# A change to a kernel

A Trainium2 kernel in raw Bass. Each change is traced through the code before it is run; then its result is given, and at the end why.

## The inputs

From the reference program:

~~~python
D_MODEL = 1024
BATCH = 1
SEQ = 256
DEPTH = 1
SSM_HEADS = 16
SSM_HEAD_DIM = 64
SSM_WIDTH = SSM_HEADS * SSM_HEAD_DIM
SSM_GROUPS = 2
SSM_STATE = 128
CONV_WIDTH = 4
CHUNK = 128
CONV_DIM = SSM_WIDTH + 2 * SSM_GROUPS * SSM_STATE
ATT_HEADS = 16
ATT_HEAD_DIM = 64
ATT_WIDTH = ATT_HEADS * ATT_HEAD_DIM
Q_BLOCK = 128
MIX_WIDTH = SSM_WIDTH + ATT_WIDTH
D_FF = 4 * D_MODEL
SPLITS = [SSM_WIDTH,
          SSM_WIDTH + CONV_DIM,
          SSM_WIDTH + CONV_DIM + SSM_HEADS,
          SSM_WIDTH + CONV_DIM + SSM_HEADS + ATT_WIDTH,
          SSM_WIDTH + CONV_DIM + SSM_HEADS + 2 * ATT_WIDTH,
          SSM_WIDTH + CONV_DIM + SSM_HEADS + 3 * ATT_WIDTH]
IN_COLS = SPLITS[-1] + ATT_HEADS
DEEPNORM_ALPHA = (2.0 * DEPTH) ** 0.25
DEEPNORM_BETA = (8.0 * DEPTH) ** -0.25
LN_EPS = 1e-5
RMS_EPS = 1e-5
DEPTH_2 = 2
N_MIXERS = 4
N_MEM = 256
EPS = 1e-6
NEG = -1e30
D_FF_2 = ((8 * D_MODEL // 3 + 255) // 256) * 256
POOL_WINDOWS = (2, 4, 8, 16)
NSA_HEADS = 16
def setup_inputs(seed=0):
    out = dict(first_inputs(seed))
    for name, value in second_inputs(seed + 1).items():
        if name != "x":
            out[name + "_2"] = value
    return out
def setup_inputs(seed=0):
    import zlib
    import numpy as np
    out = dict(_drawn_inputs(seed))
    spreads = {}
    factors = {'b_ada': 3.237,
     'conv_b': 8.0,
     'ssm_norm_w': 3.103,
     'attn_norm_w': 3.121,
     'ln1_b': 5.349,
     'ln2_b': 5.633,
     'ffn1_norm_2': 5.324,
     'mix_norm_2': 3.997,
     'xattn_norm_2': 8.0,
     'mem_norm_2': 8.0,
     'ffn2_norm_2': 6.377,
     'pool_b_2': 3.204,
     'nsa_cmp_pos_2': 2.68,
     'final_norm_2': 2.804}
    for name, (base, spread) in spreads.items():
        noise = np.random.default_rng([zlib.crc32(name.encode()), seed]).standard_normal(out[name].shape)
        drawn = base * np.exp(spread * noise) if base else spread * noise
        out[name] = __import__('jax').numpy.asarray(drawn.astype(out[name].dtype))
    for name, factor in factors.items():
        out[name] = (out[name] * factor).astype(out[name].dtype)
    return out
~~~

## The kernel

This version passes the check below. Parts that the changes do not touch are left out, as marked.

~~~python
from contextlib import ExitStack
import concourse.bass as bass
from concourse import mybir
F32 = mybir.dt.float32
F32R = mybir.dt.float32r
ACT = mybir.ActivationFunctionType
ALU = mybir.AluOpType
AX = mybir.AxisListType
P = 128
S = 256
D = 1024
KC = D // P
# ... lines 13 to 22 left out
RING = 4
SLOT = 2048
AHEAD = 2
# ... lines 26 to 40 left out
STAGES = (_XMEM(0) + [("dtf", 1, 256), ("xbc", 6, SLOT), ("z", 4, SLOT), ("q", 4, SLOT),
# ... lines 42 to 44 left out
          + _FFN(1, 1) + [("nq", 4, SLOT), ("nkc", 1, SLOT), ("nvs", 1, SLOT),
                          ("nvc", 1, SLOT), ("nvw", 1, SLOT), ("nks", 1, SLOT),
                          ("ng", 1, 384), ("nkw", 1, SLOT), ("cmpk", 2, SLOT),
                          ("cmpv", 2, SLOT), ("xk1c", 2, SLOT), ("xv1", 4, SLOT), ("no", 4, SLOT)] + _XATTN(1) + _FFN(1, 2))
MOD_SLOTS, MOD_FIRST, MOD_LATE = 24, 8, 20
_FAMILIES = {
    "att": ([("fox", 32), ("xa0", 8), ("nsw", 64), ("xa1", 8)],
            {k: None for k in ("qk", "l", "p", "tp", "pt", "pv")} | {"o": 4}),
    "res": ([("wout", 1), ("ln1", 1), ("ffout", 1), ("ln2", 1), ("f1out0", 1), ("pool", 1), ("xo0", 1),
             ("f2out0", 1), ("f1out1", 1), ("no", 1), ("xo1", 1), ("f2out1", 1)],
            {"hi": 8, "lo": 8, "sq": 8, "acc": 8, "mean": 1, "root": 1}),
    "norm": ([("wout", 1), ("ffout", 1)],
             {"xsum": 5, "shift": 1, "cent": 8, "sq8": 8, "qsum": 6, "s1": 1, "mu": 1, "s2": 1, "m": 2, "var": 1,
# ... lines 58 to 64 stand in the diff
_ODD = {("wout", "hi"): 0, ("wout", "lo"): 0, ("wout", "sq"): 0,
        ("wout", "acc"): 0, ("wout", "mean"): 0, ("wout", "root"): 0,
        ("ffout", "acc"): 0, ("ffout", "mean"): 0, ("ffout", "root"): 0,
        ("ln1", "sq"): 0, ("ln1", "acc"): 0, ("ln1", "mean"): 0, ("ln1", "root"): 0,
        ("ffout", "hi"): 0, ("ffout", "lo"): 0, ("ffout", "sq"): 0, ("ffin", "sg"): 0,
        ("f2out1", "hi"): 0, ("f2out1", "lo"): 0,
        ("f1out1", "mean"): 2, ("f1out1", "root"): 2,
# ... lines 72 to 81 left out
        self.name, self.slots, self.size, self.n0, self.j0 = name, slots, size, n0, j0
        self.source, self.first = _PIECES.get(name, (name, 0))
# ... lines 84 to 91 left out
def build(nc, w, xT_d, memT_d, par_d, rows_d, cond_d, out_d):
    st = plan()
# ... lines 94 to 97 left out
    with ctx:
# ... lines 99 to 102 left out
        with ExitStack() as a:
            raw = [sb(f"raw{b}", [P, SLOT], F32, a) for b in range(RING)]
        w_lo = [sb(f"w_lo{b}", [P, SLOT], F32R) for b in range(RING)]
        w_hi = [sb(f"w_hi{b}", [P, SLOT], F32R) for b in range(RING)]
        X = sb("X", [P, KC, S])
        x_hi = sb("x_hi", [P, KC, S], F32R)
        x_lo = sb("x_lo", [P, KC, S], F32R)
        memN = sb("memN", [P, KC, S])
        par = sb("par", [P, NPAR])
        rows = sb("rows", [P, 64])
        ident = sb("ident", [P, P])
# ... lines 114 to 116 left out
        ones_d = sb("ones_d", [P, P])
        ones = sb("ones", [P, P])
        zero = sb("zero", [P, 1])
        early = sb("early", [P, 1])
        eps1 = sb("eps1", [P, 1])
        eps2 = sb("eps2", [P, 1])
        mod = sb("mod", [P, 48])
        mod1 = sb("mod1", [P, 48])
        ln_mod = sb("ln_mod", [P, 2, KC])
        R = sb("R", [P, S])
        Rs = sb("Rs", [P, S])
        RT = sb("RT", [P, 2])
        RTs = sb("RTs", [P, 2])
        acc = sb("acc", [P, S])
# ... lines 131 to 133 left out
        icnt = sb("icnt", [P, 4, 16])
# ... lines 135 to 143 left out
        tok = {n: sb("tok_" + n, [P, 2, 32]) for n in ("v", "mag", "e", "den", "y", "y2", "poly", "sp")}
# ... lines 145 to 168 left out
        cond = place("cond", [P, D], F32, 8)
# ... lines 170 to 176 left out
        T8 = place("T8", [P, KC, S], F32, 64)
# ... lines 178 to 186 left out
        mh = place("mh", [P, KC, S], F32R, 48)
        ml = place("ml", [P, KC, S], F32R, 56)
        V0 = place("V0", [P, 2, D], F32, 16)
# ... lines 190 to 196 left out
        kT = place("kT", [P, KC, S], F32, 24)
# ... lines 198 to 222 left out
        G = [pb(f"G{b}") for b in range(2)]
        L = [pb(f"L{b}") for b in range(2)]
        T = [pb(f"T{b}") for b in range(2)]
        O = [pb(f"O{b}") for b in range(2)]
# ... lines 227 to 230 left out
        def q(name):
            key = SHARED[name][0] if name in SHARED else name.replace(".", "_")
            if key not in sems:
                sems[key] = sem(key)
            return sems[key]
        def nth(name, count):
            return (SHARED[name][1] if name in SHARED else 0) + count
        s_load = [sem(f"s_load{b}") for b in range(RING)]
        s_hi = sem("s_hi")
        s_lo = sem("s_lo")
        s_mm = sem("s_mm")
        s_ev = [sem(f"s_ev{b}") for b in range(2)]
        s_in = sem("s_in")
        s_par = sem("s_par")
        s_rows = sem("s_rows")
# ... lines 246 to 259 left out
        def turn_starts(attention_name):
            count = len(beside_slots[attention_name])
# ... lines 262 to 268 left out
        def quarters(attention_name, step, first):
            turn, part, steps = turn_of(attention_name, step)
# ... lines 271 to 275 left out
        def pc(name, k=0):
            return par[:, COL[name] + k:COL[name] + k + 1]
        def bc(ap, shape):
            return ap.broadcast_to(shape)
# ... lines 280 to 286 left out
        def taken(eng, j, i=0, groups=4):
            eng.wait_ge(s_ev[j % 2], j // 2 + 1 + i * (groups // 2))
        def all_taken(eng, j):
            for back in (1, 2):
                taken(eng, j - back)
        def tiles2(bank):
            return bank[:, :].rearrange("p (f c) -> p f c", f=2)
        def h8(ap):
            return ap.rearrange("p (h d) -> p h d", h=8)
# ... lines 296 to 303 stand in the diff
                    sp.wait_ge(s_mm, n - RING + 1 + i * RING)
                sp.dma_start(raw[n % RING][:, 0:s.size], w[s.source][s.first + slot + i * RING]).then_inc(s_load[n % RING], 16)
# ... lines 306 to 312 stand in the diff
                    sp.wait_ge(s_spill, 32)
                    sp.dma_start(Xk[:], mem_kv[0]).then_inc(s_back, 16)
                    sp.dma_start(Xv[:], mem_kv[1]).then_inc(s_back, 16)
                if turns >= 2:
                    with sp.Fori(0, turns) as i:
# ... lines 318 to 328 stand in the diff
                        sp.dma_start(mem_kv[1], V0[:]).then_inc(s_spill, 16)
            for ft in range(KC):
                sp.wait_ge(q("final"), ft + 1)
                sp.dma_start(out_d[:, ft, :], T8[:, ft, :]).then_inc(s_out, 16)
            sp.wait_ge(s_out, 16 * KC)
        @block.tensor
        def _(pe):
            mm = nc.tensor.matmul
            def mm3(out, l_hi, l_lo, r_hi, r_lo, start, stop):
                mm(out, l_hi, r_hi, start=start, stop=False)
                mm(out, l_hi, r_lo, start=False, stop=False)
                return mm(out, l_lo, r_hi, start=False, stop=stop)
            def slot_begins(s, slot, j, i, groups):
                pe.wait_ge(s_lo, s.n0 + slot + 1 + i * RING)
                if j is not None and j >= 2:
                    pe.wait_ge(s_ev[j % 2], j // 2 + i * (groups // 2))
            def gemm_a(s, slot, j, x_h, x_l, kn=KC, nf=2, k0=0, start=True, stop=True,
                       ready=None, i=0, groups=4, between=None):
                n = s.n0 + slot
                slot_begins(s, slot, j if start else None, i, groups)
                wh = w_hi[n % RING][:, 0:kn * nf * P].rearrange("p (k f c) -> p k f c", k=kn, f=nf)
                wl = w_lo[n % RING][:, 0:kn * nf * P].rearrange("p (k f c) -> p k f c", k=kn, f=nf)
                by_input = [(f, k) for k in range(kn) for f in range(nf)]
                by_output = [(f, k) for f in range(nf) for k in range(kn)]
                for f, k in by_input if ready else by_output:
                    if ready and f == 0:
                        pe.wait_ge(q(ready), nth(ready, k + 1))
                    if between and f == 1 and k == 0:
                        between()
                    last = mm3(G[j % 2][:, f * S:f * S + S], wh[:, k, f, :], wl[:, k, f, :],
                               x_h[:, k0 + k, :], x_l[:, k0 + k, :], start and k == 0 and not (ready and f),
                               stop and k == kn - 1 and not (ready and f < nf - 1))
                last.then_inc(s_mm, 1)
            def gemm_b(s, slot, j, x_h, x_l, width=256, ready=None, k0=0):
                n = s.n0 + slot
                slot_begins(s, slot, j, 0, 4)
                wh = w_hi[n % RING][:, 0:KC * width].rearrange("p (k c) -> p k c", k=KC)
                wl = w_lo[n % RING][:, 0:KC * width].rearrange("p (k c) -> p k c", k=KC)
                for t in range(2):
                    for k in range(KC):
                        if ready and t == 0:
                            pe.wait_ge(q(ready), nth(ready, k + 1))
# ... lines 371 to 374 left out
            def share(attention_name, at_, x_h, x_l, ready=None):
                turn, part, steps = turn_of(attention_name, at_)
# ... lines 377 to 385 left out
                wh = w_hi[n % RING][:, :].rearrange("p (k c) -> p k c", k=KC)
                wl = w_lo[n % RING][:, :].rearrange("p (k c) -> p k c", k=KC)
# ... lines 388 to 398 left out
            def mean(name, bank, by_token=False):
# ... lines 400 to 409 left out
            def by_token(bank, src, start, stop):
                for t in range(2):
                    last = mm(bank[:, t:t + 1], src[:, t * P:(t + 1) * P], ones_d[:, 0:1], start=start and t == 0, stop=stop and t == 1)
                return last
            def filling(name, turn):
                s = st[name]
                wh = w_hi[s.n0 % RING][:, :].rearrange("p (k f c) -> p k f c", k=KC, f=2)
                wl = w_lo[s.n0 % RING][:, :].rearrange("p (k f c) -> p k f c", k=KC, f=2)
                done = [0]
# ... lines 419 to 432 left out
            def moments(name, s, nf, tiles, fill, rest_of_fill):
# ... lines 434 to 441 left out
                for ft in (KC - 2, KC - 1):
                    taken(pe, s.j0 + ft // nf)
                    first, last = ft == KC - 2 and not rest, ft == KC - 1
# ... lines 445 to 471 left out
            def attention(name, heads, hd, keys, qk, pv, beside=None):
                units = [(h, t) for h in range(heads) for t in range(2)]
                per = 512 // hd
                for step in range(len(units) + 3):
                    if step < len(units):
# ... lines 477 to 479 left out
                        qk(h, t, L[step % 2]).then_inc(q(name + ".qk"), 1)
# ... lines 481 to 492 left out
                    if step >= 3:
# ... lines 494 to 499 left out
                            pe.wait_ge(q(name + ".o"), nth(name + ".o", 2 * (half - 1) + t + 1))
                        nch = (nk + P - 1) // P
                        for c in range(nch):
                            w_ = min(P, nk - c * P)
                            last = mm(O[t][:, (h % per) * hd:(h % per + 1) * hd], PT[u % 2][0:w_, c, :],
                                      pv(h, c), start=c == 0, stop=c == nch - 1)
                        last.then_inc(q(name + ".pv"), 1)
# ... lines 507 to 516 stand in the diff
            for slot in range(6):
                gemm_a(st["xbc"], slot, st["xbc"].j0 + slot, x_hi, x_lo)
            def z_slot(slot):
                gemm_b(st["z"], slot, st["z"].j0 + slot, x_hi, x_lo)
            pe.wait_ge(q("ssm.conv"), 4)
            for g in range(2):
                last = nc.tensor.transpose(L[0][:, g * P:(g + 1) * P], XB[:, 8 + g, 0:P], ident[:])
            last.then_inc(q("ssm.bt"), 1)
            for cg in range(4):
                c, g = divmod(cg, 2)
                last = mm(O[0][:, cg * P:(cg + 1) * P], XB[:, 8 + g, c * P:(c + 1) * P],
# ... lines 528 to 535 left out
            mm(L[1][0:H, 2 * P:3 * P], drop[:, 1, :], U[:], start=False, stop=True).then_inc(q("ssm.cs"), 1)
# ... lines 537 to 557 left out
            def from_states():
                for g in range(2):
                    pe.wait_ge(q("ssm.st"), g + 1)
                    mm(L[g][:, :], XB[:, 10 + g, P:2 * P], STt[:, g, :], start=True, stop=True).then_inc(q("ssm.off"), 1)
# ... lines 562 to 602 left out
            for slot in range(4):
                gemm_a(s, slot, s.j0 + slot, hid_hi, hid_lo, k0=8, ready="foxt.lo" if slot == 0 else None,
                       between=(lambda: shift("wout", 4)) if slot == 2 else None)
            moments("wout", s, 2, 4, filling("xk1a", 0), 2 * KC - 6)
            def gemm_pair(s, ready, inside):
                for step in range(KC + 1):
                    for slot in range(2):
# ... lines 610 to 618 left out
                        wh = w_hi[n % RING][:, :].rearrange("p (k f c) -> p k f c", k=KC, f=2)
                        wl = w_lo[n % RING][:, :].rearrange("p (k f c) -> p k f c", k=KC, f=2)
# ... lines 621 to 678 left out
            def xattn(l, before):
                name = f"xa{l}"
                j = {x: st[f"x{x}{l}"].j0 for x in "qo"}
                for slot in range(4):
                    gemm_a(st[f"xq{l}"], slot, j["q"] + slot, x_hi, x_lo,
                           ready=before + ".lo" if slot == 0 else None)
# ... lines 685 to 695 left out
                for slot in range(4):
                    gemm_a(st[f"xo{l}"], slot, j["o"] + slot, hid_hi, hid_lo,
                           ready=name + "t.lo" if slot == 0 else None)
# ... lines 699 to 702 left out
            wh = w_hi[s.n0 % RING][:, :].rearrange("p (g k c) -> p g k c", g=4, k=2)
            wl = w_lo[s.n0 % RING][:, :].rearrange("p (g k c) -> p g k c", g=4, k=2)
# ... lines 705 to 730 left out
            for slot in range(4):
                gemm_a(st["nq"], slot, st["nq"].j0 + slot, x_hi, x_lo,
                       ready="f1out1.lo" if slot == 0 else None)
# ... lines 734 to 739 left out
            for b, name in enumerate(("cmpk", "cmpv")):
                pe.wait_ge(q("nsa.bk"), b + 1)
                for slot in range(2):
# ... lines 743 to 745 left out
                    wh = w_hi[n % RING][:, :].rearrange("p (k c) -> p k c", k=KC)
                    wl = w_lo[n % RING][:, :].rearrange("p (k c) -> p k c", k=KC)
# ... lines 748 to 802 left out
            for slot in range(4):
                gemm_a(st["no"], slot, st["no"].j0 + slot, hid_hi, hid_lo,
                       ready="nsat.lo" if slot == 0 else None)
# ... lines 806 to 816 left out
        def _(act):
            act_ = nc.scalar.activation
            own = Chain(act, "act_own")
            at = [0]
# ... lines 821 to 824 left out
            def splits_to(k):
                while at[0] <= min(k, len(split_order) - 1):
                    split(*split_order[at[0]])
                    at[0] += 1
            def result(s, slot, i=0):
                act.wait_ge(s_mm, s.n0 + slot + 1 + i * RING)
            def root(name, bank, eps, event=".mean", count=1, out=Rs[:]):
                act.wait_ge(q(name + event), nth(name + event, count))
                act_(out, bank, ACT.Sqrt, bias=eps[:]).then_inc(q(name + ".root"), 1)
            def copies(s, outs, func=ACT.Copy, scale=1.0):
                for slot in range(s.slots):
                    splits_to(s.n0 + slot + AHEAD)
                    result(s, slot)
                    act_(outs(slot), tiles2(G[(s.j0 + slot) % 2]), func, scale=scale).then_inc(s_ev[(s.j0 + slot) % 2], 1)
# ... lines 839 to 844 left out
            def features_hi(name, chunk0, gain=None):
                for b in range(4):
                    act.wait_ge(q(name + ".tr"), nth(name + ".tr", b + 1))
                    for f in range(2):
                        ft = 2 * b + f
                        act_(hid_hi[:, chunk0 + ft, :], turn_bank[b][:, f * S:(f + 1) * S], ACT.Copy,
                             scale=pc(gain, ft) if gain else 1.0).then_inc(q(name + ".hi"), 1)
# ... lines 852 to 882 left out
            def hi_and_squares(name, ft, gain, squares=True):
                if gain:
                    act_(x_hi[:, ft, :], X[:, ft, :], ACT.Copy, scale=pc(*gain(ft))).then_inc(q(name + ".hi"), 1)
                if squares:
                    act_(T8[:, ft, :], X[:, ft, :], ACT.Square).then_inc(q(name + ".sq"), 1)
# ... lines 888 to 898 left out
            def ffn_in(s, before, width, chunks):
                def slot_(slot, i=0):
                    j = s.j0 + slot
                    if chunks == 2:
                        result(s, slot, i)
                        act_(sg[slot % 2][:, :], G[j % 2][:, :], ACT.Relu).then_inc(s_ev[j % 2], 1)
# ... lines 905 to 909 left out
                    act_(hid_hi[:, bass.ds(c0, chunks), :], hb[slot % 2][:, 0:width].rearrange("p (k c) -> p k c", k=chunks),
                         ACT.Copy).then_inc(q(s.name + ".hi"), 1)
                for slot in range(4):
                    splits_to(s.n0 + slot + AHEAD)
                    if slot == 0 and before:
                        root(before, L[0][:, 0:S], eps2)
                    slot_(slot)
                if s.name == "ffin":
                    act.wait_ge(q("k1_out"), 16)
                turns = (s.slots - AHEAD) // RING - 1
                with act.Fori(0, turns) as i:
                    for slot in range(4, 8):
                        split(s, slot + AHEAD, i)
                        slot_(slot, i)
                at[0] += turns * RING
# ... lines 925 to 953 stand in the diff
                act_(negA[:], rows[:, 32:48], ACT.Exp).then_inc(q("ssm.exp"), 1)
            def z_silu(slot):
                z = st["z"]
                splits_to(z.n0 + slot + AHEAD)
                result(z, slot)
                if slot == 0:
                    act.wait_ge(s_spill, 32)
                act_(Zs[:, :, slot * 256:(slot + 1) * 256], tiles2(G[(z.j0 + slot) % 2]), ACT.Silu)\
                    .then_inc(s_ev[(z.j0 + slot) % 2], 1)
            splits_to(st["dtf"].n0 + AHEAD)
            act.wait_ge(q("ssm.pad"), 1)
            for slot in range(s.slots):
# ... lines 966 to 968 left out
                act_(CX[:, f0:f0 + 2, 3:3 + S], tiles2(G[(s.j0 + slot) % 2]), ACT.Copy)\
                    .then_inc(s_ev[(s.j0 + slot) % 2], 1)
# ... lines 971 to 979 left out
            act_(BT[:], L[0][:, 0:S].rearrange("p (g c) -> p g c", g=2), ACT.Copy).then_inc(q("ssm.bts"), 1)
            z_silu(0)
            for b in range(4):
# ... lines 983 to 986 left out
                act_(XsT[:, t, fh * 512:(fh + 1) * 512], T[b % 2][:, :], ACT.Copy).then_inc(q("ssm.xt"), 1)
# ... lines 988 to 992 left out
            act_(dend[:], L[1][:, 0:H], ACT.Exp).then_inc(q("ssm.ex"), 1)
            act_(dout[:], L[1][:, H:2 * H], ACT.Exp).then_inc(q("ssm.ex"), 1)
            act_(cum[:], L[1][0:H, P:3 * P], ACT.Copy).then_inc(q("fox.sum"), 1)
            for u in range(8):
# ... lines 997 to 1000 left out
                if u == 3:
                    for g in range(2):
                        act.wait_ge(q("ssm.state"), g + 1)
                        act_(STt[:, g, :], G[g][:, :], ACT.Copy).then_inc(q("ssm.st"), 1)
            row_squares("ssmt", Y, xce[:])
            s = st["q"]
            for slot in range(4):
# ... lines 1008 to 1013 left out
                last.then_inc(s_ev[(s.j0 + slot) % 2], 1)
# ... lines 1015 to 1017 left out
            for slot in range(4):
# ... lines 1019 to 1023 left out
                last.then_inc(s_ev[(s.j0 + slot) % 2], 1)
            copies(st["v"], lambda k: V[:, :, k * 256:(k + 1) * 256])
            act_(X[:], X[:], ACT.Copy, scale=ALPHA).then_inc(q("wout.ax"), 1)
# ... lines 1027 to 1038 left out
            act_(early[:], zero[:], ACT.Sqrt)
            act.wait_ge(q("fox.head"), 1)
            for t in range(2):
                half_squares(1, t)
                act.wait_ge(q("fox.ss"), 3 + t)
                act_(rtoks[:, t:t + 1], rhalf[:, 2 + t:3 + t], ACT.Sqrt, bias=rhalf[:, 4 + t:5 + t], scale=1.0 / D)\
                    .then_inc(q("fox.norm"), 1)
            act.wait_ge(q("fox.r0"), 1)
# ... lines 1047 to 1052 stand in the diff
                        last = act_(dst, memN[:, ft, :], ACT.Copy, scale=pc("mem", 8 + ft))
                    last.then_inc(q("m1.hi"), 1)
            def layer_norm(name, s, after, nf, per, tiles, fill, turn):
                if name != "wout":
                    act.wait_ge(q("ln1.x"), 1)
                    act_(X[:], X[:], ACT.Copy, scale=ALPHA).then_inc(q(name + ".ax"), 1)
                for g in range(KC // nf):
# ... lines 1060 to 1062 left out
                    if g == tiles // nf:
                        for ft in range(tiles):
                            act.wait_ge(q(name + ".cent"), nth(name + ".cent", ft + 1))
                            act_(T8[:, ft, :], X[:, ft, :], ACT.Square).then_inc(q(name + ".sq8"), 1)
# ... lines 1067 to 1069 left out
                    for ft in range(max(tiles, g * nf), g * nf + nf):
                        taken(act, s.j0 + g)
                        act_(T8[:, ft, :], X[:, ft, :], ACT.Square).then_inc(q(name + ".sq8"), 1)
                splits_to(fill.n0 + AHEAD + 1)
                act.wait_ge(q(name + ".var"), nth(name + ".var", 1))
                act_(dev[:, 2:4], dev[:, 2:4], ACT.Sqrt, bias=eps1[:]).then_inc(q(name + ".dev"), 1)
# ... lines 1076 to 1081 left out
                act_(k1[turn][:], tiles2(O[1]), ACT.Copy).then_inc(q("k1_ev"), 1)
            def after1(ft):
                if ft == 0:
                    act.wait_ge(q("ln1.mod"), 1)
                for dst in (x_hi, T8):
                    last = act_(dst[:, ft, :], X[:, ft, :], ACT.Identity, bias=ln_mod[:, 1, ft:ft + 1],
                                scale=ln_mod[:, 0, ft:ft + 1])
                last.then_inc(q("ln1.hi"), 1)
            def after2(ft):
                act_(x_hi[:, ft, :], X[:, ft, :], ACT.Identity, bias=lnf[:, 1, ft:ft + 1], scale=lnf[:, 0, ft:ft + 1])
                act_(X[:, ft, :], X[:, ft, :], ACT.Identity, bias=pc("ln2_b", ft), scale=pc("ln2_g", ft))\
                    .then_inc(q("ln2.hi"), 1)
                for done in (ft - 1,) if 0 < ft < KC - 1 else (ft - 1, ft) if ft else ():
                    act.wait_ge(q("ln2.hi"), nth("ln2.hi", done + 1))
# ... lines 1096 to 1121 left out
            for g in (0, 2):
                act.wait_ge(q("pmix.mm"), g + 1)
                for t in range(2):
                    last = act_(UT[:, t, g * S:(g + 1) * S], pool_bank[g][:, t * S:(t + 1) * S], ACT.Copy,
                                scale=RT[:, t:t + 1])
# ... lines 1127 to 1225 left out
        def _(dve):
            v = nc.vector
            own = Chain(dve, "dve_own")
            at, mods = [0], [0]
            def modulation_half(k, f):
                w_, load = mod_buffer(k)
                if f == 0:
                    dve.wait_ge(q(f"ada_load{load[0]}"), load[1])
                part = w_[:, f * D:(f + 1) * D]
# ... lines 1235 to 1251 left out
            def modulations_to(count):
                while mods[0] < count:
                    modulation()
# ... lines 1255 to 1263 left out
            def splits_to(k):
                while at[0] <= min(k, len(split_order) - 1):
                    split(*split_order[at[0]])
                    at[0] += 1
            def result(s, slot, i=0):
                dve.wait_ge(s_mm, s.n0 + slot + 1 + i * RING)
# ... lines 1270 to 1303 left out
            def attention(name, heads, hd, keys, masks, base, take, beside_=lambda step: None):
                units = [(h, t) for h in range(heads) for t in range(2)]
                per = 512 // hd
                for step in range(len(units) + 3):
                    if step < len(units):
# ... lines 1309 to 1313 left out
                        v.tensor_tensor_reduce(out=Lm[step % 2][:, 0:nk], in0=L[step % 2][:, 0:nk], in1=masks(t),
                                               scale=-1.0, scalar=3e38, op0=ALU.add, op1=ALU.min,
# ... lines 1316 to 1376 left out
            def ffn_in(s, before, width, chunks, lead=RING, beside_=None):
                def lo(slot, i=0):
                    dve.wait_ge(q(s.name + ".hi"), nth(s.name + ".hi", slot + 1 + i * RING))
# ... lines 1380 to 1384 left out
                def slot_(slot, split_ahead, i=0):
                    j = s.j0 + slot
                    if chunks == 1:
                        result(s, slot, i)
                        v.tensor_tensor(gu[slot % 2][:], tiles2(G[j % 2]), bc(R[:].unsqueeze(1), [P, 2, S]), ALU.mult)\
                            .then_inc(s_ev[j % 2], 1)
# ... lines 1391 to 1408 left out
                    if beside_:
                        beside_(slot)
                turns = (s.slots - AHEAD - lead) // RING
                with dve.Fori(0, turns) as i:
                    for slot in range(lead, lead + RING):
                        slot_(slot, lambda: split(s, slot + AHEAD, i), i)
                at[0] += turns * RING
# ... lines 1416 to 1463 stand in the diff
            v.tensor_scalar(tok["v"][:, :, 16:32], tok["v"][:, :, 16:32], -1.0, None, ALU.mult).then_inc(q("ssm.v"), 1)
            def steps_and_gates():
                dve.wait_ge(q("ssm.exp"), 2)
                own(v.tensor_scalar(tok["den"][:], tok["e"][:], 2.0, None, ALU.add))
                own(v.reciprocal(tok["y"][:], tok["den"][:]))
                own(v.tensor_tensor(tok["y"][:], tok["y"][:], tok["e"][:], ALU.mult))
                own(v.tensor_tensor(tok["y2"][:], tok["y"][:], tok["y"][:], ALU.mult))
                own(v.tensor_scalar(tok["poly"][:], tok["y2"][:], 2.0 / 17, 2.0 / 15, ALU.mult, ALU.add))
                for k in (13, 11, 9, 7, 5, 3, 1):
                    own(v.tensor_tensor(tok["poly"][:], tok["poly"][:], tok["y2"][:], ALU.mult))
                    own(v.tensor_scalar(tok["poly"][:], tok["poly"][:], 2.0 / k, None, ALU.add))
                own(v.tensor_tensor(tok["poly"][:], tok["poly"][:], tok["y"][:], ALU.mult))
                own(v.scalar_tensor_tensor(tok["sp"][:], tok["v"][:], 0.0, tok["poly"][:], ALU.max, ALU.add))
                own(v.tensor_copy(dt_t[:], tok["sp"][:, :, 0:16]))
                own(v.tensor_scalar(negA[:], negA[:], -1.0, None, ALU.mult))
                v.tensor_tensor(a_t[:], dt_t[:], bc(negA[:].unsqueeze(1), [P, 2, H]), ALU.mult).then_inc(q("ssm.a"), 1)
# ... lines 1480 to 1505 left out
            v.tensor_tensor(xce[:].rearrange("p (h d) -> p h d", h=H), xc[:, 0, :].rearrange("p (h d) -> p h d", h=H),
                            bc(dend[:].unsqueeze(2), [P, H, HD]), ALU.mult).then_inc(q("ssm.xce"), 1)
            dve.wait_ge(q("ssm.cbm"), 1)
            for u in range(9):
# ... lines 1510 to 1513 left out
                if u and u % 2 == 0:
# ... lines 1515 to 1519 left out
                    v.tensor_tensor(Y[:, c, cols], O[g][:, :], Y[:, c, cols], ALU.add).then_inc(q("ssm.yo"), 1)
                    if c == 1:
                        dve.wait_ge(q("ssm.off"), g + 1)
                        tmp = T8[:, 0:2, :].rearrange("p a b -> p (a b)")
                        own(v.tensor_tensor(h8(tmp), h8(L[g][:, :]), heads8(dout[:, 8 * g:8 * g + 8]), ALU.mult))
                        dve.wait_ge(q("ssm.yo"), u // 2)
                        own(v.tensor_tensor(Y[:, c, cols], Y[:, c, cols], tmp, ALU.add))
            dve.wait_ge(q("ssm.yo"), 4)
            v.tensor_tensor(Y[:], Y[:], Zs[:], ALU.mult).then_inc(q("ssmt.in"), 1)
            row_scale("ssmt", Y)
            for name in "qkv":
                for slot in range(4):
# ... lines 1532 to 1537 stand in the diff
            biased(16, 24)
            dve.wait_ge(q("wout.ax"), 1)
            def beside_fox(step):
                ends = [start + 1 for start in turn_starts("fox")[1:]]
                if step in ends:
                    gated_update(st["wouta"], ends.index(step), 2, 1, 16)
                if step in (1, 4, 7, 10):
                    modulation_half(18 + step // 6, step // 3 % 2)
                if step == 26:
                    dve.wait_ge(q("fox.ss"), 2)
                    v.tensor_scalar(rhalf[:, 4:6], rhalf[:, 0:2], 1.0 / D, EPS1, ALU.mult, ALU.add)\
# ... lines 1549 to 1551 left out
            for t in range(2):
                dve.wait_ge(q("fox.norm"), t + 1)
                v.reciprocal(rtok[:, t:t + 1], rtoks[:, t:t + 1]).then_inc(q(f"fox.r{t}"), 1)
# ... lines 1555 to 1559 left out
            def layer_norm(name, s, gate0, nf, per, tiles, lo, fill):
                def next_split(slot, part):
                    n = fill.n0 + AHEAD + slot
                    c = slice(part * SLOT // 4, (part + 1) * SLOT // 4)
                    if part == 0:
                        dve.wait_ge(s_hi, n + 1)
                    last = v.tensor_tensor(w_lo[n % RING][:, c], raw[n % RING][:, c], w_hi[n % RING][:, c].bitcast(F32),
                                           ALU.subtract)
                    if part == 3:
                        last.then_inc(s_lo, 1)
# ... lines 1570 to 1572 left out
                for g in range(KC // nf):
                    if per > 1:
                        splits_to(s.n0 + g * per + per - 1 + AHEAD)
                    if g == tiles // nf:
                        dve.wait_ge(q(name + ".shift"), nth(name + ".shift", 1))
                        for ft in range(KC):
                            if ft < tiles:
                                taken(dve, s.j0 + ft // nf)
                            v.scalar_tensor_tensor(X[:, ft, :], L[0][:, 0:S], -float(KC) / tiles, X[:, ft, :],
                                                   ALU.mult, ALU.add).then_inc(q(name + ".cent"), 1)
# ... lines 1583 to 1724 left out
                v.scalar_tensor_tensor(x_lo[:, ft, :], memN[:, ft, :], pc("mem", 8 + ft), x_hi[:, ft, :].bitcast(F32),
                                       ALU.mult, ALU.subtract).then_inc(q("mem1.lo"), 1)
            splits_over(st["cmpv"])
            splits_to(st["xk1c"].n0 + AHEAD)
            def gated_take(half, t):
                branch, part = divmod(half, 2)
# ... lines 1731 to 1778 left out
        def _(pool):
# ... lines 1780 to 1784 left out
            def zeros(name, even, odd):
                if name == "fox":
                    pool.wait_ge(q("ssmt.tr"), 4)
                else:
                    pool.wait_ge(s_mm, st["f1out1"].n0 + 16)
                    pool.wait_ge(q("f1out1.acc"), nth("f1out1.acc", KC))
                own(g_.memset(even[HD:P], 0.0))
                own(g_.memset(odd[0:HD], 0.0))
                g_.nop().then_inc(q(name + ".zero"), 1)
            def load_modulation(k):
                w_, load = mod_buffer(k)
# ... lines 1796 to 1799 left out
                g_.dma_start(w_[:], w["ada"][k]).then_inc(q(f"ada_load{load[0]}"), 16)
# ... lines 1801 to 1817 left out
            g_.nop().then_inc(q("consts"), 1)
            for k in range(MOD_FIRST):
                pool.wait_ge(s_load[min(k, 2) + 1], 16)
# ... lines 1821 to 1823 left out
            g_.nop().then_inc(q("ssm.pad"), 1)
            pool.wait_ge(q("ssm.a"), 1)
            for u in range(8):
                c, g, hq = u // 4, u // 2 % 2, u % 2
                if u >= 2:
                    pool.wait_ge(q("ssm.seg"), u - 1)
                g_.tensor_tensor(AS[u % 2][:], bc(SG[:, P:2 * P].unsqueeze(1), [P, 4, P]),
                                 bc(a_t[:, c, 8 * g + 4 * hq:8 * g + 4 * hq + 4].unsqueeze(2), [P, 4, P]), ALU.mult)\
# ... lines 1832 to 1838 stand in the diff
                                                bc(rows[:, 48:64].unsqueeze(2), [P, H, HD]), ALU.mult)
                    last.then_inc(q("ssm.dx"), 1)
            def attention_bias():
                own(g_.memset(qz[0][HD:P], 1.0))
                own(g_.memset(qz[1][0:HD], 1.0))
                pool.wait_ge(q("fox.sum"), 1)
                for half in range(2):
                    g_.dma_start(kz[half][HD - half * HD:HD - half * HD + 1, :, :], cum[half:H:2, :])\
                        .then_inc(q("fox.bias"), 16)
# ... lines 1848 to 1854 left out
            g_.tensor_copy(cond_late[:], cond[:]).then_inc(q("cond_late"), 1)
            for k in (MOD_LATE, MOD_LATE + 1):
                load_modulation(k)
            def sums(name, src, event, tiles=KC):
                for ft in range(tiles):
# ... lines 1860 to 1862 left out
                    else:
                        pool.wait_ge(q(name + ".acc"), nth(name + ".acc", ft))
                        ins = g_.tensor_tensor(acc[:], acc[:], src[:, ft, :], ALU.add)
                    ins.then_inc(q(name + ".acc"), 1)
            def squares(name, tiles=KC):
                sums(name, T8, lambda ft: pool.wait_ge(q(name + ".sq"), nth(name + ".sq", ft + 1)), tiles)
            def moments(name, s, nf, tiles):
                def added(event, count, dst, src, first):
                    if first:
                        g_.tensor_copy(dst[:], src).then_inc(q(event), 1)
                    else:
                        pool.wait_ge(q(event), nth(event, count))
                        g_.tensor_tensor(dst[:], dst[:], src, ALU.add).then_inc(q(event), 1)
# ... lines 1876 to 1957 left out
def lay_out(x):
# ... lines 1959 to 2004 left out
    cond = np.ascontiguousarray(np.broadcast_to(g("c"), (P, D)))
    return out, _features(g("x")[0]), _features(g("mem_2")[0]), par, rows, cond
def kernel(**inputs):
# ... lines 2008 to 2010 left out
    streams, x, mem, par, rows, cond = lay_out(inputs)
# ... lines 2012 to 2023 left out
~~~

## The check

Each version is built for the chip and then run in the instruction-level simulator with its race detector on. The run must end, and the outputs must be finite and agree with the reference within bounds. A version can fail by a data race, a semaphore race, a deadlock, NaN or inf, wrong values, a read of memory that it has not written, or a refusal by the build. The simulator fills memory that was never written with NaN and refuses most reads of bytes that still belong to an earlier tile.

## Change 1, to the kernel above

~~~diff
--- before.py
+++ after.py
@@ -58,7 +58,9 @@
               "c2": 8, "dev": 1, "rt": 1, "rb": 1, "xn": 8, "ax": 1}),
     "ffn": ([("ffin", 16), ("f1in0", 22), ("f2in0", 22), ("f1in1", 22), ("f2in1", 22)],
             {k: None for k in ("sg", "h", "hi", "lo")}),
-    "tok": ([("ln2", 1), ("end", 1)], {"rt": 1, "rb": 1}),
+    "tok": ([("mem", 1), ("ln2", 1), ("end", 1)], {"rt": 1, "rb": 1}),
+    "start": ([("h0mod", 1), ("kT", 1), ("memN", 1)], {"done": 1}),
+    "first": ([("mem0", 8), ("w0", 3)], {"hi": None, "lo": None}),
     "mix": ([("ssmt", 1), ("foxt", 1), ("xa0t", 1), ("nsat", 1), ("xa1t", 1)],
             {"y": 1, "tr": 4, "hi": 8, "lo": 8}),
 }
@@ -296,8 +298,12 @@
         block = ctx.enter_context(nc.Block())
         @block.sync
         def _(sp):
-            sp.dma_start(memN[:], memT_d).then_inc(q("mem_in"), 16)
             sp.dma_start(par[:], par_d).then_inc(s_par, 16)
+            for half in range(2):
+                tiles = slice(half * KC // 2, (half + 1) * KC // 2)
+                sp.dma_start(memN[:, tiles, :], memT_d[:, tiles, :]).then_inc(q(f"mem_in{half}"), 16)
+            sp.dma_start(raw[0][:, 0:SLOT // 2], w["xk0"][0][:, 0:SLOT // 2]).then_inc(q("w0.in"), 16)
+            sp.dma_start(raw[0][:, SLOT // 2:SLOT], w["xk0"][0][:, SLOT // 2:SLOT]).then_inc(s_load[0], 16)
             def load(s, slot, i=0):
                 n = s.n0 + slot
                 if n >= RING:
@@ -306,7 +312,7 @@
             for s in st.values():
                 turns = s.slots // RING
                 if s.name == "dtf":
-                    all_taken(sp, st["xv0"].j0)
+                    sp.wait_ge(q("kT.done"), nth("kT.done", 1))
                     sp.dma_start(mem_kv[0], kT[:]).then_inc(s_spill, 16)
                 if s.name == "xo0":
                     sp.wait_ge(s_mm, st["f1out0"].n0 + 16)
@@ -318,11 +324,12 @@
                         for slot in range(RING):
                             load(s, slot, i)
                 for slot in range(turns * RING if turns >= 2 else 0, s.slots):
-                    load(s, slot)
+                    if s.n0 + slot:
+                        load(s, slot)
                     if s.n0 + slot == 1:
                         sp.dma_start(rows[:], rows_d).then_inc(s_rows, 16)
-                        sp.dma_start(cond[:], cond_d).then_inc(q("cond_in"), 16)
-                    if s.n0 + slot == 3:
+                        sp.dma_start(cond[:], cond_d).then_inc(s_rows, 16)
+                    if s.n0 + slot == 5:
                         sp.dma_start(X[:], xT_d).then_inc(s_in, 16)
                     if s.name == "xbc" and slot == 4:
                         all_taken(sp, st["dtf"].j0)
@@ -507,10 +514,28 @@
                     if beside:
                         beside(step)
             pe.wait_ge(q("consts"), 1)
-            pe.wait_ge(q("mem.acc"), 1)
-            mm(L[1][:, 0:S], ones_d[:], T8[:, 0, :], start=True, stop=True).then_inc(q("mem.var"), 1)
-            for slot in range(4):
-                gemm_a(st["xk0"], slot, st["xk0"].j0 + slot, mh, ml, ready="mem0.lo" if slot == 0 else None)
+            wh = w_hi[0][:, :].rearrange("p (k f c) -> p k f c", k=KC, f=2)
+            wl = w_lo[0][:, :].rearrange("p (k f c) -> p k f c", k=KC, f=2)
+            for k in range(KC):
+                if k < KC - 2:
+                    pe.wait_ge(q("w0.lo"), nth("w0.lo", k // 2 + 1))
+                else:
+                    pe.wait_ge(s_lo, 1)
+                pe.wait_ge(q("mem0.lo"), k + 1)
+                for f in range(2):
+                    last = mm3(G[0][:, f * S:f * S + S], wh[:, k, f, :], wl[:, k, f, :], mh[:, k, :], ml[:, k, :],
+                               k == 0 and f == 0, k == KC - 1 and f == 1)
+            last.then_inc(s_mm, 1)
+            def memory_mean():
+                pe.wait_ge(q("mem.acc"), 1)
+                by_token(T[0], T8[:, 0, :], True, True).then_inc(q("mem.mean"), 1)
+            def memory_factor():
+                pe.wait_ge(q("mem.rt"), nth("mem.rt", 1))
+                for t in range(2):
+                    last = mm(O[0][:, t * P:(t + 1) * P], bc(RT[:, t:t + 1], [P, P]), ident[:], start=True, stop=True)
+                last.then_inc(q("mem.rb"), 1)
+            for slot in range(1, 4):
+                gemm_a(st["xk0"], slot, st["xk0"].j0 + slot, mh, ml, between=(None, memory_mean, None, memory_factor)[slot])
             for slot in range(4):
                 gemm_b(st["xv0"], slot, st["xv0"].j0 + slot, mh, ml)
             gemm_b(st["dtf"], 0, st["dtf"].j0, x_hi, x_lo, width=32, ready="h0.lo")
@@ -925,29 +950,47 @@
                 for slot in range(4 + 4 * turns, s.slots):
                     splits_to(s.n0 + slot + AHEAD)
                     slot_(slot)
-            act.wait_ge(q("mem_in"), 16)
-            act_(T8[:], memN[:], ACT.Square).then_inc(q("mem.sq"), 1)
-            act.wait_ge(q("consts"), 1)
-            root("mem", L[1][:, 0:S], eps2, ".var")
-            splits_to(0)
             act.wait_ge(s_par, 16)
             for ft in range(KC):
-                act.wait_ge(q("mem0.t"), ft + 1)
-                act_(mh[:, ft, :], T8[:, ft, :], ACT.Copy).then_inc(q("mem0.hi"), 1)
+                act.wait_ge(q(f"mem_in{ft // (KC // 2)}"), 16)
+                act_(mh[:, ft, :], memN[:, ft, :], ACT.Copy, scale=pc("mem", ft)).then_inc(q("mem0.hi"), 1)
+            for part in range(4):
+                c = slice(part * SLOT // 4, (part + 1) * SLOT // 4)
+                act.wait_ge(*((q("w0.in"), 16) if part < 2 else (s_load[0], 16)))
+                act_(w_hi[0][:, c], raw[0][:, c], ACT.Copy).then_inc(q("w0.hi") if part < 3 else s_hi, 1)
+            at[0] += 1
+            act_(T8[:], memN[:], ACT.Square).then_inc(q("mem.sq"), 1)
             splits_to(1)
-            act.wait_ge(q("cond_in"), 16)
+            act.wait_ge(s_rows, 32)
             act_(cond[:], cond[:], ACT.Silu).then_inc(q("cact"), 1)
+            act.wait_ge(q("consts"), 1)
+            act_(early[:], zero[:], ACT.Sqrt)
+            splits_to(2)
+            root("mem", T[0][:, 0:2], eps2, out=RTs[:])
             copies(st["xk0"], lambda k: kT[:, 2 * k:2 * k + 2, :])
-            for ft in range(KC):
-                act.wait_ge(q("h0.t"), ft + 1)
-                act_(x_hi[:, ft, :], T8[:, ft, :], ACT.Copy).then_inc(q("h0.hi"), 1)
-            copies(st["xv0"], lambda k: V0[:, :, k * 256:(k + 1) * 256])
+            s = st["xv0"]
+            act.wait_ge(q("mem.rt"), nth("mem.rt", 1))
+            for slot in range(4):
+                splits_to(s.n0 + slot + AHEAD)
+                result(s, slot)
+                for t in range(2):
+                    last = act_(V0[:, t, slot * 256:(slot + 1) * 256], G[(s.j0 + slot) % 2][:, t * S:(t + 1) * S],
+                                ACT.Copy, scale=RT[:, t:t + 1])
+                last.then_inc(s_ev[(s.j0 + slot) % 2], 1)
+                if slot == 2:
+                    act.wait_ge(s_in, 16)
+                    act.wait_ge(q("h0mod.done"), nth("h0mod.done", 1))
+                    for ft in range(KC):
+                        for dst in (x_hi, T8):
+                            last_ = act_(dst[:, ft, :], X[:, ft, :], ACT.Identity, bias=mod[:, ft:ft + 1],
+                                         scale=mod1[:, 8 + ft:9 + ft])
+                        last_.then_inc(q("h0.hi"), 1)
             s = st["xbc"]
             def conv_silu(ft, count):
                 act.wait_ge(q("ssm.cv"), count)
                 act_(XB[:, ft, :], XB[:, ft, :], ACT.Silu).then_inc(q("ssm.conv"), 1)
             def exps():
-                act.wait_ge(s_rows, 16)
+                act.wait_ge(s_rows, 32)
                 act.wait_ge(q("ssm.v"), 1)
                 own(act_(tok["mag"][:], tok["v"][:], ACT.Abs))
                 act_(tok["e"][:], tok["mag"][:], ACT.Exp, scale=-1.0).then_inc(q("ssm.exp"), 1)
@@ -1047,6 +1090,7 @@
             act_(AO[:, 0, :], AO[:, 0, :], ACT.Copy, scale=rtok[:, 0:1]).then_inc(q("foxt.y"), 1)
             splits_to(st["wouta"].n0 + 3 + AHEAD)
             features_hi("foxt", 8, "attn_w")
+            act.wait_ge(q("memN.done"), nth("memN.done", 1))
             def memory_hi(turn, tiles):
                 for ft in tiles:
                     for dst in (m1h[turn][:, ft, :], m1f[turn][:, ft, :]):
@@ -1416,48 +1460,49 @@
                 for slot in range(lead + RING * turns, s.slots):
                     slot_(slot, lambda: splits_to(s.n0 + slot + AHEAD))
                 lo(s.slots - 1)
-            dve.wait_ge(q("consts"), 1)
-            own(v.reciprocal(icnt[:], icnt[:]))
+            dve.wait_ge(s_par, 16)
+            for ft in range(KC):
+                dve.wait_ge(q("mem0.hi"), ft + 1)
+                v.scalar_tensor_tensor(ml[:, ft, :], memN[:, ft, :], pc("mem", ft), mh[:, ft, :].bitcast(F32),
+                                       ALU.mult, ALU.subtract).then_inc(q("mem0.lo"), 1)
+            for part in range(4):
+                c = slice(part * SLOT // 4, (part + 1) * SLOT // 4)
+                dve.wait_ge(*((q("w0.hi"), nth("w0.hi", part + 1)) if part < 3 else (s_hi, 1)))
+                v.tensor_tensor(w_lo[0][:, c], raw[0][:, c], w_hi[0][:, c].bitcast(F32), ALU.subtract)\
+                    .then_inc(q("w0.lo") if part < 3 else s_lo, 1)
+            at[0] += 1
             dve.wait_ge(q("mem.sq"), 1)
             for half in (4, 2):
                 own(v.tensor_tensor(T8[:, 0:half, :], T8[:, 0:half, :], T8[:, half:2 * half, :], ALU.add))
             v.tensor_tensor(T8[:, 0, :], T8[:, 0, :], T8[:, 1, :], ALU.add).then_inc(q("mem.acc"), 1)
-            dve.wait_ge(s_par, 16)
-            dve.wait_ge(q("mem.root"), 1)
-            own(v.reciprocal(R[:], Rs[:]))
-            for ft in range(KC):
-                v.scalar_tensor_tensor(T8[:, ft, :], memN[:, ft, :], pc("mem", ft), R[:], ALU.mult, ALU.mult)\
-                    .then_inc(q("mem0.t"), 1)
-            splits_to(0)
-            for ft in range(KC):
-                dve.wait_ge(q("mem0.hi"), ft + 1)
-                v.tensor_tensor(ml[:, ft, :], T8[:, ft, :], mh[:, ft, :].bitcast(F32), ALU.subtract)\
-                    .then_inc(q("mem0.lo"), 1)
             splits_to(1)
-            dve.wait_ge(q("cact"), 1)
-            dve.wait_ge(q("mem0.t"), KC)
-            own(v.tensor_tensor(memN[:], memN[:], bc(R[:].unsqueeze(1), [P, KC, S]), ALU.mult))
+            dve.wait_ge(q("consts"), 1)
+            own(v.reciprocal(icnt[:], icnt[:]))
             own(v.tensor_tensor(pool_bs[:], par[:, COL["pool_b"]:COL["pool_b"] + 8],
                                 par[:, COL["pool_s"]:COL["pool_s"] + 8], ALU.mult))
-            for slot in range(4):
-                modulations_to(2 * slot + 2)
+            dve.wait_ge(q("cact"), 1)
+            for slot, count in enumerate((1, 2, 3, 4, 6, 8)):
+                modulations_to(count)
                 splits_to(slot + AHEAD)
+                if slot == 1:
+                    dve.wait_ge(q("mem.root"), 1)
+                    v.reciprocal(RT[:], RTs[:]).then_inc(q("mem.rt"), 1)
             biased(0, 16)
-            dve.wait_ge(s_in, 16)
-            for ft in range(KC + 1):
-                if ft < KC:
-                    v.tensor_scalar(T8[:, ft, :], X[:, ft, :], mod1[:, 8 + ft:9 + ft], mod[:, ft:ft + 1],
-                                    ALU.mult, ALU.add).then_inc(q("h0.t"), 1)
-                if ft:
-                    dve.wait_ge(q("h0.hi"), ft)
-                    v.tensor_tensor(x_lo[:, ft - 1, :], T8[:, ft - 1, :], x_hi[:, ft - 1, :].bitcast(F32),
-                                    ALU.subtract).then_inc(q("h0.lo"), 1)
+            dve.nop().then_inc(q("h0mod.done"), 1)
+            dve.wait_ge(q("mem.rb"), nth("mem.rb", 1))
+            own(v.tensor_copy(R[:], O[0][:, 0:S]))
+            all_taken(dve, st["xv0"].j0)
+            v.tensor_tensor(kT[:], kT[:], bc(R[:].unsqueeze(1), [P, KC, S]), ALU.mult).then_inc(q("kT.done"), 1)
+            for ft in range(KC):
+                dve.wait_ge(q("h0.hi"), ft + 1)
+                v.tensor_tensor(x_lo[:, ft, :], T8[:, ft, :], x_hi[:, ft, :].bitcast(F32),
+                                ALU.subtract).then_inc(q("h0.lo"), 1)
             splits_over(st["xv0"])
             s = st["dtf"]
             splits_to(s.n0 + AHEAD)
             result(s, 0)
             t32 = lambda c0: bc(rows[:, c0:c0 + 32].unsqueeze(1), [P, 2, 32])
-            dve.wait_ge(s_rows, 16)
+            dve.wait_ge(s_rows, 32)
             v.tensor_tensor(tok["v"][:], G[s.j0 % 2][:, 0:64].rearrange("p (t c) -> p t c", t=2), t32(0), ALU.add)\
                 .then_inc(s_ev[s.j0 % 2], 1)
             taken(dve, s.j0)
@@ -1532,6 +1577,9 @@
                     splits_to(st[name].n0 + slot + AHEAD)
                     if mods[0] < 18:
                         modulation()
+                    if name == "k" and slot == 0:
+                        v.tensor_tensor(memN[:], memN[:], bc(R[:].unsqueeze(1), [P, KC, S]), ALU.mult)\
+                            .then_inc(q("memN.done"), 1)
                     if name == "q" and slot == 3:
                         features_lo("ssmt", 0, "ssm_w")
             causal = lambda t: mask[:, P:2 * P] if t == 0 else mask[:, :]
@@ -1832,7 +1880,7 @@
                     .then_inc(q("ssm.as"), 1)
                 if u == 1:
                     pool.wait_ge(q("ssm.xt"), 4)
-                    pool.wait_ge(s_rows, 16)
+                    pool.wait_ge(s_rows, 32)
                     for t in range(2):
                         last = g_.tensor_tensor(Y[:, t, :].rearrange("p (h d) -> p h d", h=H),
                                                 XsT[:, t, :].rearrange("p (h d) -> p h d", h=H),
~~~

### Trace

1. The hunks in order.
 - Tables: "tok" gains "mem" first. New families "start" (h0mod, kT, memN; `done`) and "first" (mem0 8, w0 3; `hi`, `lo`).
 - SP: memN loads in two halves, and `raw[0]` in two halves (`w0.in`, `s_load[0]`). The kT spill waits on `kT.done`, slot 0 is skipped in the loop, cond counts on `s_rows`, and X loads at n=5.
 - PE: a hand-written first gemm into `G[0]`, a mean into `T[0]`, and a factor into `O[0]`.
 - ACT: mh comes straight from memN, slot 0 is split in four parts, V0 is scaled by RT, and h0 moves from DVE to ACT. A `memN.done` wait is added.
 - DVE: ml, w_lo parts, RT, R from `O[0]`, kT scaling and x_lo. memN scaling moves to "k" slot 0.
 - Waits on `s_rows` become 32 on ACT, DVE and Pool.

2. Algebra. RMS normalisation is a factor per token. kT has tokens on the free axis and is multiplied by `R`. V0 has tokens on partitions and takes `scale=RT[:, t:t + 1]`. `by_token` uses T8 as the stationary operand and `ones_d[:, 0:1]` as moving, giving token sums in columns 0 and 1 of `T[0]`. `root` with `eps2`, then the reciprocal, gives RT. The factor matmul gives out[m,n] = sum over k of RT[k,t]·I[k,n] = RT[n,t], which is R on every partition. The values agree with the removed path.

3. Does the first gemm address its weights right? One k is 2·128 = 256 columns, and a part is 512, so part = k//2. For k=0, `w0.lo` at offset 8 gives a wait of 9. For k=4,5 it is 11, and for k=6,7 `s_lo` 1. DVE posts eight `mem0.lo`, then three `w0.lo`, then `s_lo`, so the waits match. ACT posts eight `mem0.hi`, three `w0.hi`, then `s_hi`, and DVE's part waits are 9, 10, 11 and `s_hi` 1. Each shared count has one producer, on ScalarE or VectorE, whose queues are strict FIFO by the Trainium skill's PSUM page.

4. Do the PSUM flags hold? `start` is set only at k=0, f=0. The same page says it clears the bits of the whole bank, so f=1 at k=0 overwrites and later k accumulate. In slots 1 to 3 `ready` is absent, so order is by output; f=0 has ended before f=1 starts. `T[0]` column 1 without start finds a clear bit. The second start in `O[0]` clears only bits, and the first half accumulates nothing more. Banks T, O and G differ, so the interruption is harmless.

5. Slot 0 load counting. `s_load[0]` receives 16 from the second half, and slot 4 brings it to 32 as the ring expects. Parts 0 and 1 wait on `w0.in`. Both sides add one to `at[0]`, so slot 0 is not split again. Slot 4 overwrites `raw[0]` only after `s_mm` reaches 1, which follows PE's wait on `s_lo` 1 and hence every ACT and DVE read of slot 0. Pool waits on `s_load[1]` to `s_load[3]`, so the split leaves it alone.

6. `s_rows` now has two DMAs. An intermediate value could mix their increments, as the skill's DMA page warns for DMAs that share a semaphore. All printed waits ask for the full 32, so none can be met early.

7. Is there a cycle at the start? ACT splits 0 to 2 without DVE, then waits for `mem.mean`. PE slot 1 needs `s_lo` 2 and `mem.acc`; DVE posts both before its modulations. After `root`, ACT copies slot 0 and, at slot 1, splits 3. DVE's trip slot=1 does `splits_to(3)`, then waits `mem.root`, already reachable. PE slot 3 needs `s_lo` 4, `s_ev[1]` 1 and `mem.rt`; DVE reaches the last just after split 3. No cycle appears.

8. Later trips. DVE trips 4 and 5 need splits 6 and 7, which ACT makes at xv0 slots 0 and 1 after `mem.rt`. At xv0 slot 2, ACT wants split 8, the dtf load, which SP holds behind `kT.done` ≥ 2. DVE reaches that after split 7, `biased`, `mem.rb` and `all_taken(dve, st["xv0"].j0)`, that is s_ev ≥ 2 on both banks from xk0 copies. None depends on split 8. ACT then waits `s_in`: X is issued at n=5, before dtf. ACT waits h0mod at 1, posted before kT. h0.hi lets DVE make x_lo and go on to splits 8 and 9. This closes.

9. The nop: `dve.nop().then_inc(q("h0mod.done"), 1)`. A nop's increment does not prove that earlier engine work has completed, per the PSUM page. Does ACT read mod1 too early? The body of `biased` is left out. In the passing version DVE read `mod1` directly after `biased(0, 16)` with only `s_in` between, and the skill's VectorE page says such a read after write needs a semaphore. So a `biased` without internal waits would already have raced there. Range 0 to 15 covers `mod[:, ft]` and `mod1[:, 8 + ft]`. The inference closes the question, though not from printed lines.

10. The three `start.done` increments are all on DVE in the order h0mod, kT, memN, and the waits are 1, 2 and 3. A wait of 3 before `memory_hi` follows the scaling.

11. T8. ACT squares, DVE folds, PE reads tile 0. ACT rewrites T8 in h0, after waiting on `mem.mean` inside `root`, so PE's read and DVE's folds are done. The pair x_hi, T8 shares one increment on the second write, in FIFO order. x_lo follows `h0.hi`.

12. memN in-place scaling. Earlier readers are ACT's mh (`mem0.hi`), ACT's square (`mem.sq`) and DVE's ml. DVE's own reads are ordered through `mem0.lo` to PE to `mem.rb`, which DVE waits on. ACT's later reads wait for `memN.done`. DVE's later read follows x_hi from ACT.

13. Does R survive until "k" slot 0? Nothing printed between writes R; the SSM part works by token, with `rtok`, RT-like columns and T8. Lines 1480 to 1505 and `row_scale` are left out. RT and RTs are read early; the printed later uses come far after.

14. V0 is written sooner than before: at xv0 slots 0 and 1 ACT no longer waits for all eight modulations. If `mod_buffer` placed early ada weights on V0's bytes, this would race. Its body is left out, and the printed placements (V0 at 16, kT at 24, cond at 8) do not show an overlap. It stays open. kT was already written beside the modulations.

15. Semaphore total. Gone: mem_in, cond_in, mem.var, mem0.t, h0.t, and the separate mem0.hi and mem0.lo. New: mem_in0, mem_in1, w0.in, mem.mean, start.done, first.hi, first.lo. Seven for seven, so the number of semaphores is unchanged. No SBUF tile is added.

16. Shift of "tok": ln2 moves from offset 0 to 1. A use of `ln2.rt` without `nth` would be wrong, but the printed code uses `nth` for shared names; the helper `mean` is left out. Operands are legal: broadcast stationary RT is fp32, DVE's `R` copy has one PSUM input, and ACT's Copy takes a pointer scale as in the foxt lines.

17. PSUM reuse. DVE's copy of `O[0]` is owned and precedes h0.lo, on which PE's dtf depends, before PE writes `O[0]` in the cg loop. ACT's read of `T[0]` precedes `mem.root`, hence `mem.rt`, which PE waits for.

18. Weighing. No printed line fails. The riskiest new access is ACT's read of `mod`/`mod1` behind a nop, closed by the earlier direct DVE read after `biased`. Residual doubt lies in V0 against the modulation buffers and in R's lifetime. The forecast is that the check passes.

Verdict before the run: it passes the check (chance of passing: 77 in 100).

### Result

The version passed the check. It also gave the right result on a Trainium2 chip.

## Why change 1 passed

A near version failed with a semaphore race:

~~~text
SemaphoreRace: Activation (I-10570) waits for semaphore $115 mem_in >= 16, which can be met by SP (I-53) (incremented it to 16) and also by SP (I-54) (incremented it to 32): on hardware the wait may pass after either.
~~~

From that version to this one:

~~~diff
--- before.py
+++ after.py
@@ -302,5 +302,5 @@
             for half in range(2):
                 tiles = slice(half * KC // 2, (half + 1) * KC // 2)
-                sp.dma_start(memN[:, tiles, :], memT_d[:, tiles, :]).then_inc(q("mem_in"), 16)
+                sp.dma_start(memN[:, tiles, :], memT_d[:, tiles, :]).then_inc(q(f"mem_in{half}"), 16)
             sp.dma_start(raw[0][:, 0:SLOT // 2], w["xk0"][0][:, 0:SLOT // 2]).then_inc(q("w0.in"), 16)
             sp.dma_start(raw[0][:, SLOT // 2:SLOT], w["xk0"][0][:, SLOT // 2:SLOT]).then_inc(s_load[0], 16)
@@ -329,5 +329,5 @@
                     if s.n0 + slot == 1:
                         sp.dma_start(rows[:], rows_d).then_inc(s_rows, 16)
-                        sp.dma_start(cond[:], cond_d).then_inc(q("cond_in"), 16)
+                        sp.dma_start(cond[:], cond_d).then_inc(s_rows, 16)
                     if s.n0 + slot == 5:
                         sp.dma_start(X[:], xT_d).then_inc(s_in, 16)
@@ -953,5 +953,5 @@
             act.wait_ge(s_par, 16)
             for ft in range(KC):
-                act.wait_ge(q("mem_in"), 16 * (ft // (KC // 2) + 1))
+                act.wait_ge(q(f"mem_in{ft // (KC // 2)}"), 16)
                 act_(mh[:, ft, :], memN[:, ft, :], ACT.Copy, scale=pc("mem", ft)).then_inc(q("mem0.hi"), 1)
             for part in range(4):
@@ -962,5 +962,5 @@
             act_(T8[:], memN[:], ACT.Square).then_inc(q("mem.sq"), 1)
             splits_to(1)
-            act.wait_ge(q("cond_in"), 16)
+            act.wait_ge(s_rows, 32)
             act_(cond[:], cond[:], ACT.Silu).then_inc(q("cact"), 1)
             act.wait_ge(q("consts"), 1)
@@ -991,5 +991,5 @@
                 act_(XB[:, ft, :], XB[:, ft, :], ACT.Silu).then_inc(q("ssm.conv"), 1)
             def exps():
-                act.wait_ge(s_rows, 16)
+                act.wait_ge(s_rows, 32)
                 act.wait_ge(q("ssm.v"), 1)
                 own(act_(tok["mag"][:], tok["v"][:], ACT.Abs))
@@ -1503,5 +1503,5 @@
             result(s, 0)
             t32 = lambda c0: bc(rows[:, c0:c0 + 32].unsqueeze(1), [P, 2, 32])
-            dve.wait_ge(s_rows, 16)
+            dve.wait_ge(s_rows, 32)
             v.tensor_tensor(tok["v"][:], G[s.j0 % 2][:, 0:64].rearrange("p (t c) -> p t c", t=2), t32(0), ALU.add)\
                 .then_inc(s_ev[s.j0 % 2], 1)
@@ -1881,5 +1881,5 @@
                 if u == 1:
                     pool.wait_ge(q("ssm.xt"), 4)
-                    pool.wait_ge(s_rows, 16)
+                    pool.wait_ge(s_rows, 32)
                     for t in range(2):
                         last = g_.tensor_tensor(Y[:, t, :].rearrange("p (h d) -> p h d", h=H),
~~~

The easiest place to break was the split of the memory load. `memN` now arrives in two DMAs from SP, and ACT's `mh` loop reads tiles 0 to 3 before it needs tiles 4 to 7. The line that keeps this right is `act.wait_ge(q(f"mem_in{ft // (KC // 2)}"), 16)`. Each half has its own semaphore, and the wait asks for everything that semaphore ever receives.

The near version put both halves on `mem_in` and waited for 16, then 32. Its message names SP I-53 (to 16) and I-54 (to 32) as increments that can each meet Activation I-10570's wait for 16. The deciding rule comes from that message. The Trainium skill's DMA page gives the reason: a DMA's 16 increments come from engines that finish independently, so a second DMA in flight can fill the first one's count. ACT could then likely read tiles that have not landed; that harm was not run on the chip.

This version still has a shared pair: `rows` and `cond` both count on `s_rows`. There every printed wait asks for 32, the total of both, so no partial mix can meet it. Folding `cond_in` into `s_rows` also offsets the second `mem_in` semaphore.

The trace in hindsight. The forecast was right. Step 6 applied the deciding rule, but only to `s_rows`. The two-half load of `memN` was merely listed in step 1, and its two semaphores were only counted in step 15, so the load the near version broke on was never tested.

Step 16 is false: "the printed code uses `nth` for shared names". Printed waits on `mem0.hi`, `mem0.lo` and `ssmt.tr` use plain counts; they hold because `mem0` and `ssmt` stand first in their families, at offset 0.

Steps 9, 13, 14 and 16 rested partly on left-out code: `biased`, `row_scale`, `mod_buffer` and `mean`. The pass settles for the simulator's checks that the nop signal, `R`'s lifetime, the earlier `V0` writes and the `ln2` offset hold. The chip run adds a right result.

To carry over. When one load is split into two DMAs, check each wait against all increments its semaphore can receive: either each DMA has its own semaphore, or every wait asks for the combined total or follows its own engine's wait for that total, or each increment that a wait does not count is ordered after that wait or after the increments it counted.
